# A change to a kernel

A Trainium2 kernel in raw Bass for eight cores. Each change is traced through the code before it is run; then its result is given, and at the end why.

## The inputs

From the reference program:

~~~python
D_MODEL = 1024
BATCH = 4
SEQ = 8192
DEPTH = 2
DEC_BATCH = 8
DEC_SEQ = 32
PAST_LEN = 1024
CHUNK = 64
EPS = 1e-6
N_HEADS = 16
N_KV_HEADS = 2
GROUP = N_HEADS // N_KV_HEADS
HEAD_DIM = 64
WINDOW = 128
WINDOW_CHUNKS = WINDOW // CHUNK
ATTN_WIDTH = N_HEADS * HEAD_DIM
KV_WIDTH = N_KV_HEADS * HEAD_DIM
POOL_WINDOWS = (2, 4, 8, 16)
POOL_GROUPS = 4
POOL_GROUP_WIDTH = D_MODEL // 8
POOL_WIDTH = POOL_GROUPS * POOL_GROUP_WIDTH
POOL_STATE = 16 - 1
SGU_LEN = 128
SGU_GROUPS = 4
SGU_GROUP_WIDTH = D_MODEL // 8
SGU_WIDTH = SGU_GROUPS * SGU_GROUP_WIDTH
N_BRANCH = 3
Q_END = ATTN_WIDTH
K_END = Q_END + KV_WIDTH
V_END = K_END + KV_WIDTH
POOL_END = V_END + POOL_WIDTH
SU_END = POOL_END + SGU_WIDTH
SV_END = SU_END + SGU_WIDTH
N_IN = SV_END + N_BRANCH * D_MODEL
IN_SPLITS = (Q_END, K_END, V_END, POOL_END, SU_END, SV_END)
D_FF = 2816
CONV_W = 3
kernel_name = "chunk_causal_hybrid_gated_encoder_step"
def setup_inputs(seed: int = 0) -> dict:
    key = jax.random.key(seed)
    ks = jax.random.split(key, 28)
    def nrm(k, shape, scale):
        return jax.random.normal(k, shape, jnp.float32) * scale
    win_cache = min(WINDOW, PAST_LEN)
    return {
        "x_prompt": nrm(ks[0], (BATCH, SEQ, D_MODEL), 1.0),
        "x_sample": nrm(ks[1], (DEC_BATCH, DEC_SEQ, D_MODEL), 1.0),
        "c_prompt": nrm(ks[2], (BATCH, D_MODEL), 1.0),
        "c_sample": nrm(ks[3], (DEC_BATCH, D_MODEL), 1.0),
        "cache_k_win": nrm(ks[4], (DEPTH, DEC_BATCH, win_cache, N_KV_HEADS, HEAD_DIM), 1.0),
        "cache_v_win": nrm(ks[5], (DEPTH, DEC_BATCH, win_cache, N_KV_HEADS, HEAD_DIM), 1.0),
        "state_pool": nrm(ks[6], (DEPTH, DEC_BATCH, POOL_STATE, POOL_WIDTH), 1.0),
        "state_ffn_conv": nrm(ks[7], (DEPTH, DEC_BATCH, CONV_W - 1, D_FF), 1.0),
        "norm1_g": 1.0 + nrm(ks[8], (DEPTH, D_MODEL), 0.05),
        "norm2_g": 1.0 + nrm(ks[9], (DEPTH, D_MODEL), 0.05),
        "w_ada": nrm(ks[10], (DEPTH, D_MODEL, 6 * D_MODEL), 0.5 * D_MODEL ** -0.5),
        "b_ada": nrm(ks[11], (DEPTH, 6 * D_MODEL), 0.02),
        "w_in": nrm(ks[12], (DEPTH, D_MODEL, N_IN), D_MODEL ** -0.5),
        "attn_sink": nrm(ks[13], (DEPTH, N_HEADS), 0.5),
        "w_o_attn": nrm(ks[14], (DEPTH, ATTN_WIDTH, D_MODEL), ATTN_WIDTH ** -0.5),
        "pool_w": nrm(ks[15], (DEPTH, POOL_GROUPS, POOL_GROUP_WIDTH, POOL_GROUP_WIDTH), POOL_GROUP_WIDTH ** -0.5),
        "pool_scale": 1.0 + nrm(ks[16], (DEPTH, POOL_WIDTH), 0.1),
        "w_o_pool": nrm(ks[17], (DEPTH, POOL_WIDTH, D_MODEL), POOL_WIDTH ** -0.5),
        "sgu_norm_g": 1.0 + nrm(ks[18], (DEPTH, SGU_WIDTH), 0.05),
        "sgu_w": nrm(ks[19], (DEPTH, SGU_GROUPS, SGU_LEN, SGU_LEN), SGU_LEN ** -0.5),
        "sgu_b": 1.0 + nrm(ks[20], (DEPTH, SGU_GROUPS, SGU_LEN), 0.1),
        "w_o_sgu": nrm(ks[21], (DEPTH, SGU_WIDTH, D_MODEL), SGU_WIDTH ** -0.5),
        "w_out": nrm(ks[22], (DEPTH, D_MODEL, D_MODEL), D_MODEL ** -0.5),
        "ffn_w_up": nrm(ks[23], (DEPTH, D_MODEL, 2 * D_FF), D_MODEL ** -0.5),
        "ffn_conv_w": nrm(ks[24], (DEPTH, CONV_W, D_FF), CONV_W ** -0.5),
        "ffn_conv_b": nrm(ks[25], (DEPTH, D_FF), 0.02),
        "ffn_w_down": nrm(ks[26], (DEPTH, D_FF, D_MODEL), D_FF ** -0.5),
        "final_norm_g": 1.0 + nrm(ks[27], (D_MODEL,), 0.05),
    }
~~~

## The kernel

This version passes the check below. Parts that the changes do not touch are left out, as marked.

~~~python
import numpy as np
from contextlib import ExitStack
import concourse.bass as bass
import concourse.mybir as mybir
from concourse.bass_utils import run_bass_kernel_spmd
F32 = mybir.dt.float32
BF16 = mybir.dt.bfloat16
AF = mybir.ActivationFunctionType
ALU = mybir.AluOpType
D = 1024
KT = 8
DFF = 2816
FT = 22
EPS = 1e-6
HALO = 384
HALF = 4096
NTOK = HALO + HALF
NTILES = 9
NBUF = 4
S_N1G, S_N2G, S_PSC, S_CW, S_CB, S_BADA, S_SINK, S_SNG, S_SGB = 0, 8, 16, 20, 86, 108, 156, 172, 176
NS = 688
KINDS = ([("sv", 0, 4096), ("q", 0, 4096), ("q", 1, 4096), ("kv", 0, 2048), ("pu", 0, 4096), ("su", 0, 4096)]
         + [("gate", i, 3072) for i in range(8)] + [("wo", i, 4096) for i in range(4)] + [("wout", i, 4096) for i in range(2)]
         + [("up", i, 4096) for i in range(11)] + [("down", i, 2816) for i in range(8)])
ROW = {k[:2]: n for n, k in enumerate(KINDS)}
WIDTH = {k[:2]: k[2] for k in KINDS}
ITEMS = [(0, 0)]
for _t in range(1, NTILES):
    ITEMS += [(_t, 0), (_t - 1, 1)]
ITEMS.append((NTILES - 1, 1))
NI = len(ITEMS)
# ... lines 32 to 39 left out
class Banks:
    def __init__(self):
        self.full = [Sig("full%d" % b) for b in range(8)]
        self.free = [Sig("free%d" % b) for b in range(8)]
        self.again()
    def again(self):
        self.turn, self.bank, self.before, self.tenants, self.now = 0, {}, {}, [[] for _ in range(8)], [None] * 8
    def take(self, key, b=None, wide=1):
        if b is None:
            b = self.turn % 8
            self.turn += 1
        self.bank[key] = b
        self.before[key] = [k for k in self.now[b:b + wide] if k is not None]
# ... lines 53 to 64 left out
    def then_inc(self, sig, key, by=1):
        if sig.name[:4] == "free":
            self.lets[key] = self.lets.get(key, 0) + 1
        else:
            sig.up(key, by)
        if self.raw is not None:
            self.raw.then_inc(sig.h, by)
# ... lines 72 to 74 left out
    def wait_ge(self, sig, key):
        if self.raw is None:
            return
        v = sig.at[key]
        if self.met.get(sig.name, 0) < v:
            self.met[sig.name] = v
            self.raw.wait_ge(sig.h, v)
    def matmul(self, out, l, r, start, stop):
        return Ins(self.raw and self.raw.matmul(out, lhsT=l, rhs=r, start=start, stop=stop), self.lets)
    def activation(self, **kw):
        return Ins(self.raw and self.raw.activation(**kw), self.lets)
# ... lines 86 to 99 left out
class Seg:
    def __init__(self, kind, c0, n, r):
        self.kind, self.c0, self.n, self.r = kind, c0, n, r
        self.cs = slice(c0, c0 + n)
def prompt_cols(t):
    return HALO if t == 0 else 512
# ... lines 106 to 112 stand in the diff
    return out + ([Seg("S", HALO, 32, 1)] if t == 0 else [])
def span(i, what):
    return slice(first(i, what), cols(ITEMS[i][0]))
def blocks(i):
    t = ITEMS[i][0]
    out = [(c // 128, c, 128) for c in range(first(i, "mix"), prompt_cols(t), 128)]
    return out + ([(HALO // 128, HALO, 32)] if t == 0 else [])
def key_blocks(i):
    t = ITEMS[i][0]
# ... lines 122 to 127 stand in the diff
    if i == 0 and kind == "up":
        return 1, g
    if i == 1 and (kind, g) == ("gate", 0):
        return 1, 11
    return None
def build_program():
    nc = bass.Bass("TRN2", target_bir_lowering=False)
    st = ExitStack()
    def din(name, shape):
        return nc.dram_tensor(name, list(shape), F32, kind="ExternalInput").ap()
    def dout(name, shape):
        return nc.dram_tensor(name, list(shape), F32, kind="ExternalOutput").ap()
    xTp = din("xTp", [D, NTOK])
    xTs = din("xTs", [D, 32])
    cT_d = din("cT", [128, KT, 2])
# ... lines 143 to 146 left out
    fng_d = din("fng", [128, KT])
# ... lines 148 to 173 left out
    XT = [sb("xT%d" % i, [128, KT, 512], F32) for i in range(3)]
    HT = [sb("hT%d" % i, [128, KT, 512], BF16) for i in range(2)]
    qT = sb("qT", [128, KT, 512], BF16)
    yaT = sb("yaT", [128, KT, 512], BF16)
# ... lines 178 to 191 left out
    vn = sb("vn", [128, 4, 512], BF16)
# ... lines 193 to 195 left out
    acc = [sb("acc%d" % i, [128, 512], F32) for i in range(4)]
# ... lines 197 to 200 left out
    fng = sb("fng", [128, KT], F32)
# ... lines 202 to 208 left out
    cT = sb("cT", [128, KT, 2], F32)
    scT = sb("scT", [128, KT, 2], BF16)
    modT = [sb("modT%d" % l, [128, 48, 2], F32) for l in range(2)]
    s1 = [sb("s1_%d" % l, [128, KT, 2], F32) for l in range(2)]
    s2 = [sb("s2_%d" % l, [128, KT, 2], F32) for l in range(2)]
    g1h = [sb("g1h_%d" % l, [128, KT, 2], F32) for l in range(2)]
    es = [sb("es%d" % l, [128, 16], F32) for l in range(2)]
    ss4 = sb("ss4", [128, 8], F32)
# ... lines 217 to 223 left out
    psum = st.enter_context(nc.psum_tensor("ps", [128, 8, 512], F32))
    sguw_f = acc[0][:, :].rearrange("p (g i) -> p g i", g=4)
    sgumask = acc[1][:, 0:128]
    ps = Banks()
# ... lines 228 to 233 left out
    SC, SQ, RSTD, H, RS, SSQ, LN, AB, ACC0, GELU, PUIN, ES = [Sig(n) for n in (
        "silu_c", "squares", "rstd", "h", "rs4", "ss4", "act_step", "ab", "acc0", "gelu_a", "pool_state_in", "exp_sink")]
    INIT, MOD, NT, FIN, SQF, DT, VN, SS0, PU, SGU, PM, M, APV, ACC, ROWS, STEP = [Sig(n) for n in (
        "constants", "mod", "norm_tmp", "y_rows", "squares_f", "d", "vn", "ss4_zero", "pool_kept", "sgu", "p_masked",
        "merged", "a_kept", "acc", "rows", "dve_step")]
    signals = (W + XIN + OUT + ps.full + ps.free + [LD, LDS, LDG, LDC, SGW, SNGR, YOUT, SC, SQ, RSTD, H, RS, SSQ, LN, AB, ACC0, GELU, PUIN,
# ... lines 240 to 242 left out
    def evicted(key):
        return ps.free[ps.bank[key]], key
    groups = [("ada", 0, g) for g in range(4)]
    def queue(i, kind, n):
        for g in range(n):
            groups.append((i, kind, g))
# ... lines 249 to 256 stand in the diff
            for d2 in range(2):
                groups.append((i, "gate", 2 * m + d2))
# ... lines 259 to 264 stand in the diff
        queue(i, "up", 11)
        queue(i, "down", 8)
    place = {key: n for n, key in enumerate(groups)}
    used = {}
    def pe_program(e):
        def bank(key, b=None, wide=1):
            b = ps.take(key, b, wide)
            for k in ps.before[key]:
                e.wait_ge(*evicted(k))
            return psum[:, b, :], ps.full[b]
        def group(key, k):
            n = place[key]
            e.wait_ge(W[n % NBUF], n)
            return wbuf[n % NBUF][:, 0:WIDTH[key[1:]]].rearrange("p (k c) -> p k c", k=k)
        def done(gkey, said):
            used[place[gkey]] = said
            after = ada_after(*gkey)
            if after:
                mod_group(*after)
        def mod_group(l, g):
# ... lines 285 to 287 left out
            wv = wbuf[n % NBUF][:].rearrange("p (k c) -> p k c", k=8)
            pb, full = bank(key)
            e.wait_ge(SC, 0)
            for f4 in range(4):
                for k in range(KT):
# ... lines 293 to 302 stand in the diff
                    e.wait_ge(SQF, (i, k))
                    src = G if i < NI - 1 else HT[0]
                else:
                    e.wait_ge(SQ, (i, w, k))
                    src = HT[i % 2]
                ins = e.matmul(pb[:, cs], ones_bf[:], src[:, k, cs], k == 0, k == KT - 1)
            ins.then_inc(full, key)
        def proj(i, key, wv, col0, what, w):
            pb, full = bank(key)
            cs = span(i, what)
            for k in range(KT):
                e.wait_ge(H, (i, w, k))
                ins = e.matmul(pb[:, cs], wv[:, k, col0:col0 + 128], HT[i % 2][:, k, cs], k == 0, k == KT - 1)
            ins.then_inc(full, key)
            return full, key
        def rows(i, key, c0, n, wv, cs):
            pb, full = bank(key)
            for k in range(KT):
# ... lines 321 to 337 stand in the diff
                        said = proj(j, (j, "q", gq * 4 + f4), wv, f4 * 128, "mix", 1)
                    done((j, "q", gq), said)
            if j >= 1:
                norm(j - 1, 2)
            if j >= 2 and ITEMS[j - 2][1] == 1:
                norm(j - 2, "f")
            if j < NI:
                wv = group((j, "kv", 0), 8)
                said = proj(j, (j, "k"), wv, 0, "in", 1)
                pb, full = bank((j, "v"))
                for b in key_blocks(j):
                    for k in range(KT):
                        ins = e.matmul(pb[:, b * 128:(b + 1) * 128], HT[j % 2][:, k, b * 128:(b + 1) * 128], wv[:, k, 128:256],
                                       k == 0, k == KT - 1)
                ins.then_inc(full, (j, "v"))
                said = full, (j, "v")
                if sample or last:
                    said = rows(j, (j, "kvrows"), HALO if sample else nP - 128, 32 if sample else 128, wv, slice(0, 256))
                done((j, "kv", 0), said)
                wv = group((j, "pu", 0), 8)
                for g4 in range(4):
                    said = proj(j, (j, "pu", g4), wv, g4 * 128, "in", 1)
                if sample or last:
                    said = rows(j, (j, "purows"), HALO if sample else nP - 32, 32, wv, slice(0, 512))
                done((j, "pu", 0), said)
                wv = group((j, "su", 0), 8)
                for g4 in range(4):
                    said = proj(j, (j, "su", g4), wv, g4 * 128, "mix", 1)
                done((j, "su", 0), said)
        def pool_map(j, gi, b=None):
            t, l = ITEMS[j]
            cs = span(j, "mix")
            e.wait_ge(LDG, "all")
            pb, full = bank((j, "pool", gi), b)
            e.wait_ge(DT, (j, gi))
            if t == 0:
                e.wait_ge(DT, (j, "s", gi))
            e.matmul(pb[:, cs], poolw[l][:, gi, :], dT[:, gi, cs], True, True).then_inc(full, (j, "pool", gi))
        def gate_sum(j, g4, b=None):
            l = ITEMS[j][1]
            e.wait_ge(INIT, ("sguw", 1))
            e.wait_ge(VN, (j, blocks(j)[-1][0]))
            pb, full = bank((j, "sgu", g4), b)
            for b, c0, n in blocks(j):
                ins = e.matmul(pb[:, c0:c0 + n], vn[0:n, b, g4 * 128:(g4 + 1) * 128], sguw[l][0:n, g4, 0:n], True, True)
            ins.then_inc(full, (j, "sgu", g4))
# ... lines 384 to 389 stand in the diff
                    for br in range(3):
                        said = proj(i, (i, "gate", br, dt_), wv, br * 128, "mix", 1)
                    done((i, "gate", dt_), said)
                if m == 0:
                    e.wait_ge(*evicted((i, "pool", 3)))
                    e.wait_ge(SGU, (i, 3))
                    e.wait_ge(*evicted((i, "t", len(steps(i)) - 1)))
                wb = group((i, "wo", m), 1)[:, 0, :]
# ... lines 398 to 400 left out
                for d2 in range(2):
                    dt_ = 2 * m + d2
                    for what, wk, src, nk in (("oa", wa, yaT, 8), ("op", wp, dT, 4), ("og", wg, uuT, 4)):
                        pb, full = bank((i, what, dt_))
                        for k in range(nk):
                            ins = e.matmul(pb[:, cs], wk[:, k, d2 * 128:(d2 + 1) * 128], src[:, k, cs], k == 0, k == nk - 1)
                        ins.then_inc(full, (i, what, dt_))
# ... lines 408 to 413 stand in the diff
                    dt_ = gq * 4 + f4
                    pb, full = bank((i, "out", dt_))
                    for k in range(KT):
                        e.wait_ge(M, (i, k))
                        ins = e.matmul(pb[:, cs], wv[:, k, f4 * 128:(f4 + 1) * 128], qT[:, k, cs], k == 0, k == KT - 1)
                    ins.then_inc(full, (i, "out", dt_))
# ... lines 420 to 425 stand in the diff
                    proj(i, (i, "a", 2 * j + fi), wv, fi * 128, "ff", 2)
                    said = proj(i, (i, "b", 2 * j + fi), wv, 256 + fi * 128, "ff", 2)
# ... lines 428 to 438 stand in the diff
            done((i, "down", dt_), (full, (i, "down", dt_)))
        def scores(j, r):
            t, l = ITEMS[j]
            c0, nq, hh = steps(j)[r]
            sb_ = [bank((j, "s", r, g), 2 * g, 2) for g in range(2)]
            for kb in range(2):
                for g in range(2):
                    rows_ = slice(64 * g, 64 * g + 64)
                    if nq == 128:
                        kk, nk = KK[l][rows_, c0 + 128 * kb:c0 + 128 * kb + 128], 128
                    elif kb == 0:
# ... lines 450 to 452 left out
                    ins = e.matmul(psum[0:nk, 2 * g + kb, 0:4 * nq], kk, qT[rows_, 4 * hh:4 * hh + 4, c0:c0 + nq], True, True)
                    if kb == 1:
                        ins.then_inc(sb_[g][1], (j, "s", r, g))
        def values(j, r):
            t, l = ITEMS[j]
            c0, nq, hh = steps(j)[r]
            _, full = bank((j, "o", r), 4, 2)
            for g in range(2):
                e.wait_ge(PM, (j, r, g))
                for x in range(4):
                    for kb in range(2):
                        if nq == 128:
                            vv, nk = VV[l][:, c0 // 128 + kb, g, 0:65], 128
                        elif kb == 0:
                            vv, nk = VVc[l][:, g, 0:65], 128
                        else:
                            vv, nk = VVs[:, g, 0:65], 32
                        ins = e.matmul(psum[0:nq, 4 + g, 65 * x:65 * x + 65], P[g][0:nk, 512 * kb + x * nq:512 * kb + (x + 1) * nq], vv,
                                       kb == 0, kb == 1)
# ... lines 472 to 478 stand in the diff
            ins.then_inc(full, (j, "t", r))
        def both(i):
            j = i + 1
            n = len(steps(j)) if j < NI else 0
# ... lines 483 to 486 left out
                if ITEMS[j][0] == 0:
                    e.wait_ge(*evicted((j, "kvrows")))
                e.wait_ge(LDG, "all")
                e.wait_ge(INIT, "rest")
# ... lines 491 to 514 stand in the diff
            gate_sum(0, g4)
        both(-1)
        for i in range(NI):
            merge(i)
            project(i + 1)
            up(i)
            both(i)
        norm(NI - 1, "f")
    outs = []
    for j in range(NI + 1):
        if j < NI and ITEMS[j][0] in (0, NTILES - 1):
            outs += [(j, what) for what in (["osgu"] if ITEMS[j][0] == 0 else []) + ["kvrows", "purows"]]
        if j and ITEMS[j - 1][0] in (0, NTILES - 1):
            outs += [(j - 1, "arows", g) for g in range(11)]
    ROWSLOT = {key: n % 2 for n, key in enumerate(outs)}
    def act_program(e):
        def psum_of(key):
            b = ps.bank[key]
            e.wait_ge(ps.full[b], key)
            return psum[:, b, :], ps.free[b]
        def x_ready(i, w, k):
# ... lines 536 to 538 left out
            elif l == 0:
                e.wait_ge(XIN[t % 3], t)
            else:
                e.wait_ge(*evicted((IDX[t, 0], "down", k)))
        def square(i, w, k):
            cs = span(i, "in" if w == 1 else "ff")
            x_ready(i, w, k)
            e.activation(out=HT[i % 2][:, k, cs], in_=XT[ITEMS[i][0] % 3][:, k, cs], func=AF.Square).then_inc(SQ, (i, w, k))
        def root(i, w):
            cs = span(i, {1: "in", 2: "ff", "f": "y"}[w])
            r, key = rstd[w == 2], (i, "n", w)
            pb, free = psum_of(key)
            done = [f for f in range(i - 2 if w == 1 else i) if ITEMS[f][1] == 1]
            if w != 2 and done:
                e.wait_ge(FIN, (done[-1], 7))
            e.activation(out=r[:, cs], in_=pb[:, cs], func=AF.Ln, bias=epsb[:, 0:1], scale=1.0 / D).then_inc(free, key)
            e.wait_ge(free, key)
            e.activation(out=r[:, cs], in_=r[:, cs], func=AF.Exp, scale=-0.5).then_inc(RSTD, (i, w))
        def shift(i, w, k):
            l = ITEMS[i][1]
            e.wait_ge(MOD, (l, "A" if w == 1 else "B"))
            e.wait_ge(NT, (i, w, k))
            for sg in segs(i, "in" if w == 1 else "ff"):
                ins = e.activation(out=HT[i % 2][:, k, sg.cs], in_=acc[k % 4][:, sg.cs], func=AF.Identity,
                                   bias=modT[l][:, (0 if w == 1 else 24) + k, sg.r:sg.r + 1])
            ins.then_inc(H, (i, w, k))
        def project(j):
            if j < NI:
                t, l = ITEMS[j]
# ... lines 568 to 583 stand in the diff
                    pb, free = psum_of((j, "q", f))
                    e.activation(out=qT[:, f, cs], in_=pb[:, cs], func=AF.Copy, scale=0.125).then_inc(free, (j, "q", f))
                e.wait_ge(SSQ, (j, places[-1][0]))
                e.activation(out=rs4[:, 0:4], in_=ss4[:, 0:4], func=AF.Ln, bias=epsb[:, 0:1], scale=1.0 / 512).then_inc(LN, (j, "rs"))
                e.wait_ge(LN, (j, "rs"))
                e.activation(out=rs4[:, 0:4], in_=rs4[:, 0:4], func=AF.Exp, scale=-0.5).then_inc(RS, j)
            if j >= 1:
                root(j - 1, 2)
            if j >= 2 and ITEMS[j - 2][1] == 1:
                root(j - 2, "f")
# ... lines 594 to 602 left out
            for s in range(4):
                if j >= 1:
                    shift(j - 1, 2, 2 * s)
                    shift(j - 1, 2, 2 * s + 1)
                if j < NI:
                    pb, free = psum_of((j, "pu", s))
                    ki = first(j, "in")
                    ins = e.activation(out=puTb[:, s, 16 + ki:16 + nP], in_=pb[:, ki:nP], func=AF.Copy)
                    if sample:
                        ins = e.activation(out=puTs[l][:, s, 16:48], in_=pb[:, HALO:HALO + 32], func=AF.Copy)
                    ins.then_inc(free, (j, "pu", s))
            if j < NI:
                for g4 in range(4):
                    pb, free = psum_of((j, "su", g4))
                    e.activation(out=uuT[:, g4, cs], in_=pb[:, cs], func=AF.Gelu_apprx_tanh).then_inc(free, (j, "su", g4))
        def pooled(j, gi):
            l = ITEMS[j][1]
            cs = span(j, "mix")
            pb, free = psum_of((j, "pool", gi))
            e.activation(out=dT[:, gi, cs], in_=pb[:, cs], func=AF.Copy, scale=sm[l][:, S_PSC + gi:S_PSC + gi + 1]).then_inc(
                free, (j, "pool", gi))
        def merge(i):
            cs = span(i, "mix")
            if i == NI - 2:
                for k in range(KT):
                    square(NI - 1, 1, k)
            for m in range(4):
                for dt_ in (2 * m, 2 * m + 1):
# ... lines 631 to 645 stand in the diff
            cb = sm[l][:, S_CB:S_CB + 22]
            parts = segs(i, "ff")
            soon = t in (0, NTILES - 1)
            def gelu(f):
                for sg in parts:
                    e.wait_ge(ACC, (i, f, sg.kind))
                    ins = e.activation(out=acc[f % 4][:, sg.cs], in_=acc[f % 4][:, sg.cs], func=AF.Gelu_apprx_tanh, bias=cb[:, f:f + 1])
                ins.then_inc(GELU, (i, f))
            e.wait_ge(M, (i, 7))
            if i + 1 < NI:
                e.wait_ge(VN, (i + 1, blocks(i + 1)[-1][0]))
            for f in range(FT):
                if f >= 2:
                    e.wait_ge(ACC, (i, f - 2, parts[-1].kind))
                if f >= 4:
                    e.wait_ge(*evicted((i, "b", f - 4)))
                pa, free = psum_of((i, "a", f))
                if f == 0 and t:
                    e.wait_ge(APV, (IDX[t - 1, l], FT - 1))
                for sg in parts:
                    a0 = 0 if sg.kind == "P" else 388
                    if sg.kind == "S":
                        e.wait_ge(LDS, "all")
                    prev = aprev[l] if sg.kind == "P" else aprev_s[l]
                    e.activation(out=ab[f % 2][:, a0:a0 + 2], in_=prev[:, f, :], func=AF.Copy).then_inc(LN, (i, f, sg.kind))
# ... lines 671 to 674 left out
                    else:
                        ins.then_inc(AB, (i, f, sg.kind))
                        e.wait_ge(AB, (i, f, sg.kind))
                    e.activation(out=acc[f % 4][:, sg.cs], in_=ab[f % 2][:, a0:a0 + sg.n], func=AF.Copy,
                                 scale=cw[:, f, 0:1]).then_inc(ACC0, (i, f, sg.kind))
                if soon:
                    gelu(f)
                elif f >= 1:
# ... lines 683 to 685 left out
        def exps(j, r):
            c0, nq, hh = steps(j)[r]
            for g in range(2):
                key = (j, "s", r, g)
                b = ps.bank[key]
                e.wait_ge(ps.full[b], key)
                if r:
                    e.wait_ge(ps.full[4], (j, "o", r - 1))
# ... lines 694 to 698 left out
                ins.then_inc(ps.free[b], key)
        def turned(j, r):
            c0, nq, hh = steps(j)[r]
            pb, free = psum_of((j, "t", r))
            e.activation(out=yaT[:, 4 * hh:4 * hh + 4, c0:c0 + nq], in_=pb[:, 0:4 * nq].rearrange("p (x q) -> p x q", x=4),
                         func=AF.Copy).then_inc(free, (j, "t", r))
        def both(i):
            j = i + 1
            n = len(steps(j)) if j < NI else 0
            left = list(range(KT)) if i + 2 < NI - 1 else []
            for r in range(max(n, 8 if i >= 0 else 0)):
                if r < n:
                    exps(j, r)
                if n and i >= 0 and r < 4:
# ... lines 713 to 724 stand in the diff
        e.activation(out=scT[:], in_=cT[:], func=AF.Silu).then_inc(SC, 0)
        for l in range(2):
            e.activation(out=es[l][:], in_=sm[l][:, S_SINK:S_SINK + 16], func=AF.Exp).then_inc(ES, l)
        e.wait_ge(INIT, "ones")
        for k in range(KT):
            square(0, 1, k)
        root(0, 1)
        for k in range(KT):
            shift(0, 1, k)
# ... lines 734 to 742 left out
        root(NI - 1, "f")
    def dve_program(e):
# ... lines 745 to 749 left out
        def psum_of(key):
            b = ps.bank[key]
            e.wait_ge(ps.full[b], key)
            return psum[:, b, :], ps.free[b]
        def scaled(i, w, k):
            t, l = ITEMS[i]
            e.wait_ge(RSTD, (i, w))
            if k >= 4:
                e.wait_ge(H, (i, w, k - 4))
            for sg in segs(i, "in" if w == 1 else "ff"):
                ins = e.scalar_tensor_tensor(out=acc[k % 4][:, sg.cs], in0=XT[t % 3][:, k, sg.cs], scalar=(s1 if w == 1 else s2)[l][:, k, sg.r:sg.r + 1],
                                             in1=rstd[w == 2][:, sg.cs], op0=ALU.mult, op1=ALU.mult)
            ins.then_inc(NT, (i, w, k))
        def squares_f(i):
# ... lines 764 to 767 left out
            for k in range(KT):
                e.wait_ge(*evicted((i, "down", k)))
                e.tensor_tensor(out=out[:, k, cs], in0=XT[t % 3][:, k, cs], in1=XT[t % 3][:, k, cs], op=ALU.mult).then_inc(SQF, (i, k))
        def final(i):
            t, cs = ITEMS[i][0], span(i, "y")
            e.wait_ge(RSTD, (i, "f"))
            for k in range(KT):
# ... lines 775 to 781 left out
        def leave(key, n, width):
            pb, free = psum_of(key)
            slot = row_slot(key)
            e.tensor_copy(out=slot[0:n, 0:width], in_=pb[0:n, 0:width]).then_inc(free, key)
        def mod(l, g):
            pb, free = psum_of(("ada", l, g))
# ... lines 788 to 803 left out
        def after(i, kind, g):
            m = ada_after(i, kind, g)
            if m:
                mod(*m)
        def windows(key, buf, n, c0, lo, head):
            for gi, w in enumerate((2, 4, 8, 16)):
                u = cur = buf[:, gi, :]
                at, width, turn = lo, 1, 0
                while width < w:
                    nb = wtmp[turn]
                    turn ^= 1
# ... lines 815 to 818 left out
                ins = e.scalar_tensor_tensor(out=dT[:, gi, c0 + lo:c0 + n], in0=cur[:, 16 + lo:16 + n], scalar=1.0 / w, in1=u[:, 16 + lo:16 + n],
                                             op0=ALU.mult, op1=ALU.subtract)
                if head:
                    tb = wtmp[turn]
                    settle(ins)
                    settle(e.tensor_tensor(out=tb[:, 0:16], in0=cur[:, 16:32], in1=poolinv[:, gi, :], op=ALU.mult))
                    ins = e.tensor_tensor(out=dT[:, gi, c0:c0 + 16], in0=tb[:, 0:16], in1=u[:, 16:32], op=ALU.subtract)
                ins.then_inc(DT, key + (gi,))
                e.wait_ge(DT, key + (gi,))
        def zero_sums(j):
            if j:
                e.wait_ge(RS, j - 1)
            e.memset(ss4[:], 0.0).then_inc(SS0, j)
        def project(j):
            if j >= 2 and ITEMS[j - 2][1] == 1:
                squares_f(j - 2)
            if j < NI:
                t, l = ITEMS[j]
                nP, sample, last = prompt_cols(t), t == 0, t == NTILES - 1
# ... lines 838 to 849 left out
                for b, c0, n in blocks(j):
                    e.tensor_scalar(out=vn[0:n, b, :], in0=acc[b][0:n, :], scalar1=rs4[0:n, b:b + 1], scalar2=None,
                                    op0=ALU.mult).then_inc(VN, (j, b))
                if sample:
                    slot = row_slot((j, "osgu"))
                    b = blocks(j)[-1][0]
                    e.wait_ge(SNGR, l)
                    e.scalar_tensor_tensor(out=slot[0:32, :], in0=acc[b][0:32, :], scalar=rs4[0:32, b:b + 1], in1=sngr[:, :], op0=ALU.mult,
                                           op1=ALU.mult).then_inc(ROWS, (j, "osgu"))
                    e.wait_ge(ROWS, (j, "osgu"))
                e.wait_ge(VN, (j, blocks(j)[-1][0]))
            if j >= 1:
                for k in range(KT):
                    scaled(j - 1, 2, k)
            if j < NI:
                pb, free = psum_of((j, "k"))
                ki = first(j, "in")
                ins = e.tensor_copy(out=KK[l][:, 128 + ki:128 + nP], in_=pb[:, ki:nP])
                if sample:
                    ins = e.tensor_copy(out=KKs[:], in_=pb[:, HALO:HALO + 32])
                ins.then_inc(free, (j, "k"))
                pb, free = psum_of((j, "v"))
# ... lines 872 to 874 left out
                if sample or last:
                    pb, free = psum_of((j, "kvrows"))
# ... lines 877 to 882 left out
                e.wait_ge(*evicted((j, "pu", 3)))
# ... lines 884 to 888 left out
                windows((j,), puTb, nP, 0, first(j, "mix"), t == 1)
                if sample:
                    windows((j, "s"), puTs[l], 32, HALO, 0, False)
            if j >= 2 and ITEMS[j - 2][1] == 1:
                final(j - 2)
        def gate_sum(j, g4):
            t, l = ITEMS[j]
            sgb = sm[l][:, S_SGB:S_SGB + 512].rearrange("p (g i) -> p g i", g=4)
            cs = span(j, "mix")
            pb, free = psum_of((j, "sgu", g4))
            gain = sm[l][:, S_SNG + g4:S_SNG + g4 + 1]
            out = acc[g4]
            sg = segs(j, "mix")[0]
            nblk = sg.n // 128
            ins = e.scalar_tensor_tensor(out=out[:, sg.cs].rearrange("p (b i) -> p b i", i=128), in0=pb[:, sg.cs].rearrange("p (b i) -> p b i", i=128),
                                         scalar=gain, in1=sgb[:, g4, :].unsqueeze(1).to_broadcast([128, nblk, 128]), op0=ALU.mult, op1=ALU.add)
            if t == 0:
                ins = e.scalar_tensor_tensor(out=out[:, HALO:HALO + 32], in0=pb[:, HALO:HALO + 32], scalar=gain, in1=sgb[:, g4, 0:32],
                                             op0=ALU.mult, op1=ALU.add)
            ins.then_inc(free, (j, "sgu", g4))
            e.wait_ge(free, (j, "sgu", g4))
            e.wait_ge(*evicted((j, "su", g4)))
            e.tensor_tensor(out=uuT[:, g4, cs], in0=out[:, cs], in1=uuT[:, g4, cs], op=ALU.mult).then_inc(SGU, (j, g4))
# ... lines 912 to 917 stand in the diff
                for dt_ in (2 * m, 2 * m + 1):
                    t1, t2 = ab[0], ab[1]
                    if dt_:
                        e.wait_ge(M, (i, dt_ - 1))
                    for what, br, out in (("oa", 0, t1), ("op", 1, t2)):
                        pb, free = psum_of((i, what, dt_))
                        e.wait_ge(*evicted((i, "gate", br, dt_)))
                        e.scalar_tensor_tensor(out=out[:, cs], in0=G[:, 8 * br + dt_, cs], scalar=1.0, in1=pb[:, cs], op0=ALU.add,
                                               op1=ALU.mult).then_inc(free, (i, what, dt_))
                    e.wait_ge(free, (i, "op", dt_))
                    settle(e.tensor_tensor(out=t1[:, cs], in0=t1[:, cs], in1=t2[:, cs], op=ALU.add))
                    pb, free = psum_of((i, "og", dt_))
                    e.wait_ge(*evicted((i, "gate", 2, dt_)))
                    e.scalar_tensor_tensor(out=t2[:, cs], in0=G[:, 16 + dt_, cs], scalar=1.0, in1=pb[:, cs], op0=ALU.add,
# ... lines 932 to 945 stand in the diff
                    ins = e.scalar_tensor_tensor(out=XT[t % 3][:, dt_, sg.cs], in0=pb[:, sg.cs], scalar=g1h[l][:, dt_, sg.r:sg.r + 1],
                                                 in1=XT[t % 3][:, dt_, sg.cs], op0=ALU.mult, op1=ALU.add)
                ins.then_inc(free, (i, "out", dt_))
        def up(i):
            t, l = ITEMS[i]
            cw = sm[l][:, S_CW:S_CW + 66].rearrange("p (f j) -> p f j", j=3)
            cs, parts, soon = span(i, "ff"), segs(i, "ff"), t in (0, NTILES - 1)
            def times_b(f):
                pb, free = psum_of((i, "b", f))
                e.wait_ge(GELU, (i, f))
                e.tensor_tensor(out=G[:, f, cs], in0=acc[f % 4][:, cs], in1=pb[:, cs], op=ALU.mult).then_inc(free, (i, "b", f))
            for f in range(FT):
                for sg in parts:
                    a = ab[f % 2][:, (0 if sg.kind == "P" else 388):]
                    av = acc[f % 4][:, sg.cs]
                    e.wait_ge(ACC0, (i, f, sg.kind))
                    if sg.kind == "P":
# ... lines 963 to 968 left out
                    e.scalar_tensor_tensor(out=av, in0=a[:, 2:2 + sg.n], scalar=cw[:, f, 2:3], in1=av, op0=ALU.mult,
                                           op1=ALU.add).then_inc(ACC, (i, f, sg.kind))
                if soon:
                    times_b(f)
                elif f >= 1:
# ... lines 974 to 980 left out
        def mask(j, r):
            c0, nq, hh = steps(j)[r]
# ... lines 983 to 992 left out
                ins.then_inc(PM, (j, r, g))
        def divide(j, r):
            l = ITEMS[j][1]
            c0, nq, hh = steps(j)[r]
# ... lines 997 to 1003 stand in the diff
            settle(e.tensor_tensor(out=dv, in0=o[:, :, :, 64], in1=ev, op=ALU.add))
            settle(e.reciprocal(den[r % 2][0:nq, :], den[r % 2][0:nq, :]))
            e.tensor_tensor(out=yn[r % 2][0:nq, :].rearrange("p (x g d) -> p g x d", x=4, g=2), in0=o[:, :, :, 0:64],
                            in1=dv.unsqueeze(3).to_broadcast([nq, 2, 4, 64]), op=ALU.mult).then_inc(ps.free[4], key)
        def both(i):
            j = i + 1
            n = len(steps(j)) if j < NI else 0
            for r in range(max(n, 8 if i >= 0 else 0)):
                if r < n:
                    mask(j, r)
                if n and i >= 0 and 4 <= r < 8:
                    gate_sum(j, r - 4)
                if i >= 0 and r < 8:
                    t, l = ITEMS[i]
                    pb, free = psum_of((i, "down", r))
                    for sg in segs(i, "ff"):
                        ins = e.scalar_tensor_tensor(out=XT[t % 3][:, r, sg.cs], in0=pb[:, sg.cs], scalar=modT[l][:, 40 + r, sg.r:sg.r + 1],
                                                     in1=XT[t % 3][:, r, sg.cs], op0=ALU.mult, op1=ALU.add)
                    ins.then_inc(free, (i, "down", r))
# ... lines 1023 to 1047 left out
        for k in range(KT):
            scaled(0, 1, k)
        zero_sums(0)
        project(0)
        for g4 in range(4):
            gate_sum(0, g4)
# ... lines 1054 to 1082 left out
    def sp_program(e):
        xview = xTp.rearrange("(k p) t -> p k t", p=128)
        def load_x(t):
            if t == 0:
                e.dma_start(out=XT[0][:, :, 0:HALO], in_=xview[:, :, 0:HALO]).then_inc(XIN[0], "halo", 16)
                e.dma_start(out=XT[0][:, :, HALO:HALO + 32], in_=xTs.rearrange("(k p) t -> p k t", p=128)).then_inc(XIN[0], 0, 16)
            else:
                c0 = HALO + (t - 1) * 512
                e.dma_start(out=XT[t % 3][:, :, 0:512], in_=xview[:, :, c0:c0 + 512]).then_inc(XIN[t % 3], t, 16)
        def store_y(i):
            t = ITEMS[i][0]
            e.wait_ge(FIN, (i, 7))
            if t == 0:
                e.dma_start(out=ysT_d.rearrange("(k p) t -> p k t", p=128), in_=XT[0][:, :, HALO:HALO + 32]).then_inc(YOUT, t, 16)
            else:
                c0 = (t - 1) * 512
                e.dma_start(out=yT_d.rearrange("(k p) t -> p k t", p=128)[:, :, c0:c0 + 512], in_=XT[t % 3][:, :, 0:512]).then_inc(
                    YOUT, t, 16)
        def store(key):
            j, what = key[0], key[1]
            t, l = ITEMS[j]
            slot, o = rowb[outs.index(key) % 2], OUT[outs.index(key) % 2]
            if what == "osgu":
# ... lines 1106 to 1109 left out
            if what == "kvrows":
# ... lines 1111 to 1113 left out
            elif what == "purows":
# ... lines 1115 to 1139 left out
        for key in outs:
# ... lines 1141 to 1144 left out
        for j in range(1, NI + 1):
# ... lines 1146 to 1148 left out
            if j >= 2 and ITEMS[j - 2][1] == 1:
                t = ITEMS[j - 2][0]
                store_y(j - 2)
                if t + 3 < NTILES:
# ... lines 1153 to 1158 left out
        e.wait_ge(YOUT, NTILES - 1)
# ... lines 1160 to 1162 left out
    def walk(raws):
        ps.again()
# ... lines 1165 to 1169 left out
    ps.count(lets)
    ps.again()
# ... lines 1172 to 1186 left out
def _weights(inp):
# ... lines 1188 to 1190 left out
    for l in range(2):
# ... lines 1192 to 1201 left out
        for kind, i, width in KINDS:
            if kind == "q":
                w = _km(wq[:, i * 512:(i + 1) * 512], 8, 512)
            elif kind == "kv":
                w = _km(w_in[:, 1024:1280], 8, 256)
            elif kind in ("pu", "su", "sv"):
                c0 = {"pu": 1280, "su": 1792, "sv": 2304}[kind]
                w = _km(w_in[:, c0:c0 + 512], 8, 512)
            elif kind == "gate":
                w = _km(np.concatenate([w_in[:, 2816 + 1024 * br + 128 * i:2816 + 1024 * br + 128 * (i + 1)] for br in range(3)], axis=1), 8, 384)
            elif kind == "wo":
                cs = slice(i * 256, (i + 1) * 256)
                w = np.concatenate([_km(woa[:, cs], 8, 256), _km(wop[:, cs], 4, 256), _km(wos[:, cs], 4, 256)], axis=1)
            elif kind == "wout":
                w = _km(wout[:, i * 512:(i + 1) * 512], 8, 512)
            elif kind == "up":
# ... lines 1218 to 1220 left out
            wl[l, ROW[kind, i], :, 0:width] = w
# ... lines 1222 to 1330 left out
~~~

## The check

Each version is built for the chip and then run in the instruction-level simulator with its race detector on. The run must end, and the outputs must be finite and agree with the reference within bounds. A version can fail by a data race, a semaphore race, a deadlock, NaN or inf, wrong values, a read of memory that it has not written, or a refusal by the build. The simulator fills memory that was never written with NaN and refuses most reads of bytes that still belong to an earlier tile.

## Change 1, to the kernel above

~~~diff
--- before.py
+++ after.py
@@ -106,7 +106,10 @@
 def cols(t):
     return HALO + 32 if t == 0 else 512
 def first(i, what):
-    return 0
+    t, l = ITEMS[i]
+    if t:
+        return 0
+    return {"in": (0, 128), "mix": (128, 256), "ff": (128, HALO - 32), "y": (HALO, HALO)}[what][l]
 def segs(i, what):
     t, c0 = ITEMS[i][0], first(i, what)
     out = [Seg("P", c0, prompt_cols(t) - c0, 0)]
@@ -122,6 +125,10 @@
     return range(first(i, "in") // 128, prompt_cols(t) // 128)
 def steps(i):
     return [(c0, n, hh) for _, c0, n in blocks(i) for hh in range(2)]
+def early(j, m):
+    if j == NI - 1:
+        return range(8) if m == 2 else range(0)
+    return (range(0, 3), range(3, 6), range(6, 8), range(0))[m]
 def ada_after(i, kind, g):
     if i == 0 and kind == "gate":
         return 0, 4 + g
@@ -249,8 +256,9 @@
             if ada_after(i, kind, g):
                 groups.append(("ada",) + ada_after(i, kind, g))
     def queue_in(i):
-        for kind, n in (("sv", 1), ("q", 2), ("kv", 1), ("pu", 1), ("su", 1)):
+        for kind, n in (("q", 2), ("kv", 1), ("pu", 1), ("su", 1)):
             queue(i, kind, n)
+    queue(0, "sv", 1)
     queue_in(0)
     for i in range(NI):
         for m in range(4):
@@ -259,6 +267,8 @@
                 if ada_after(i, "gate", 2 * m + d2):
                     groups.append(("ada",) + ada_after(i, "gate", 2 * m + d2))
             groups.append((i, "wo", m))
+        if i + 1 < NI:
+            queue(i + 1, "sv", 1)
         queue(i, "wout", 2)
         if i + 1 < NI:
             queue_in(i + 1)
@@ -293,10 +303,10 @@
                     ins = e.matmul(pb[:, 2 * f4:2 * f4 + 2], wv[:, k, f4 * 128:(f4 + 1) * 128], scT[:, k, :], k == 0, k == KT - 1)
             ins.then_inc(full, key)
             used[place[key]] = (full, key)
-        def norm(i, w):
+        def norm(i, w, b=None):
             what = {1: "in", 2: "ff", "f": "y"}[w]
             key, cs = (i, "n", w), span(i, what)
-            pb, full = bank(key)
+            pb, full = bank(key, b)
             e.wait_ge(INIT, "ones")
             for k in range(KT):
                 if w == "f":
@@ -321,17 +331,18 @@
                 ins = e.matmul(pb[0:n, 0:cs.stop - cs.start], HT[i % 2][:, k, c0:c0 + n], wv[:, k, cs], k == 0, k == KT - 1)
             ins.then_inc(full, key)
             return full, key
+        def gate_rows(j):
+            wv = group((j, "sv", 0), 8)
+            for k in range(KT):
+                e.wait_ge(H, (j, 1, k))
+            for b, c0, n in blocks(j):
+                said = rows(j, (j, "sv", b), c0, n, wv, slice(0, 512))
+            done((j, "sv", 0), said)
         def project(j):
             if j < NI:
                 t, l = ITEMS[j]
                 sample, last = t == 0, t == NTILES - 1
                 nP = prompt_cols(t)
-                wv = group((j, "sv", 0), 8)
-                for k in range(KT):
-                    e.wait_ge(H, (j, 1, k))
-                for b, c0, n in blocks(j):
-                    said = rows(j, (j, "sv", b), c0, n, wv, slice(0, 512))
-                done((j, "sv", 0), said)
                 for gq in range(2):
                     wv = group((j, "q", gq), 8)
                     for f4 in range(4):
@@ -384,6 +395,7 @@
         def merge(i):
             l = ITEMS[i][1]
             cs = span(i, "mix")
+            ps.turn = 1
             for m in range(4):
                 for dt_ in (2 * m, 2 * m + 1):
                     wv = group((i, "gate", dt_), 8)
@@ -408,6 +420,8 @@
                 done((i, "wo", m), (full, (i, "og", 2 * m + 1)))
                 if i == NI - 2 and m == 1:
                     norm(NI - 1, 1)
+            if i + 1 < NI:
+                gate_rows(i + 1)
             for gq in range(2):
                 wv = group((i, "wout", gq), 8)
                 for f4 in range(4):
@@ -420,6 +434,7 @@
                 done((i, "wout", gq), (full, (i, "out", dt_)))
         def up(i):
             t, l = ITEMS[i]
+            ps.turn = 8 - (55 if t in (0, NTILES - 1) else 44) % 8
             for j in range(11):
                 wv = group((i, "up", j), 8)
                 for fi in range(2):
@@ -428,11 +443,15 @@
                 if t in (0, NTILES - 1):
                     said = rows(i, (i, "arows", j), HALO if t == 0 else 480, 32, wv, slice(0, 256))
                 done((i, "up", j), said)
-        def down(i, dt_):
+        def down(i, dt_, between):
             wv = group((i, "down", dt_), FT)
-            pb, full = bank((i, "down", dt_), 6)
+            pb, full = bank((i, "down", dt_), 7)
             cs = span(i, "ff")
             for f in range(FT):
+                if f == 11 and between and dt_ < 4:
+                    pool_map(i + 1, dt_, 4)
+                elif f == 11 and between:
+                    gate_sum(i + 1, dt_ - 4, 4)
                 e.wait_ge(*evicted((i, "b", f)))
                 ins = e.matmul(pb[:, cs], wv[:, f, :], G[:, f, cs], f == 0, f == FT - 1)
             ins.then_inc(full, (i, "down", dt_))
@@ -472,7 +491,7 @@
             ins.then_inc(full, (j, "o", r))
         def turn(j, r):
             c0, nq, hh = steps(j)[r]
-            pb, full = bank((j, "t", r), 7)
+            pb, full = bank((j, "t", r), 6)
             e.wait_ge(*evicted((j, "o", r)))
             for x in range(4):
                 ins = e.matmul(pb[:, x * nq:(x + 1) * nq], yn[r % 2][0:nq, 128 * x:128 * x + 128], ident[0:nq, 0:nq], True, True)
@@ -491,24 +510,20 @@
             for r in range(max(n, 8 if i >= 0 else 0)):
                 if r < n:
                     scores(j, r)
-                if n and i >= 0 and r < 8:
-                    if r < 4:
-                        pool_map(j, r, 7)
-                    else:
-                        gate_sum(j, r - 4, 7)
                 if i >= 0 and r < 8:
-                    down(i, r)
+                    down(i, r, n)
                 if r < n:
                     values(j, r)
                 if 1 <= r <= n:
                     turn(j, r - 1)
+            if i + 2 < NI - 1:
+                norm(i + 2, 1, 0)
             if n and n == max(n, 8 if i >= 0 else 0):
                 turn(j, n - 1)
-            if i + 2 < NI - 1:
-                norm(i + 2, 1)
         for g in range(4):
             mod_group(0, g)
         norm(0, 1)
+        gate_rows(0)
         project(0)
         for g4 in range(4):
             pool_map(0, g4)
@@ -568,16 +583,14 @@
                 nP, sample = prompt_cols(t), t == 0
                 e.wait_ge(SS0, j)
             places = blocks(j) if j < NI else []
-            for s in range(4):
-                if j >= 1:
-                    square(j - 1, 2, 2 * s)
-                    square(j - 1, 2, 2 * s + 1)
-                if s < len(places):
-                    b, c0, n = places[s]
-                    pb, free = psum_of((j, "sv", b))
-                    e.activation(out=acc[b][0:n, :], in_=pb[0:n, :], func=AF.Gelu_apprx_tanh).then_inc(free, (j, "sv", b))
-                    e.wait_ge(free, (j, "sv", b))
-                    e.activation(out=vn[0:n, b, :], in_=acc[b][0:n, :], func=AF.Square, accum_out=ss4[0:n, b:b + 1]).then_inc(SSQ, (j, b))
+            for b, c0, n in places:
+                pb, free = psum_of((j, "sv", b))
+                e.activation(out=acc[b][0:n, :], in_=pb[0:n, :], func=AF.Gelu_apprx_tanh).then_inc(free, (j, "sv", b))
+                e.wait_ge(free, (j, "sv", b))
+                e.activation(out=vn[0:n, b, :], in_=acc[b][0:n, :], func=AF.Square, accum_out=ss4[0:n, b:b + 1]).then_inc(SSQ, (j, b))
+            if j >= 1:
+                for k in range(KT):
+                    square(j - 1, 2, k)
             if j < NI:
                 cs = span(j, "mix")
                 for f in range(KT):
@@ -631,15 +644,11 @@
                     for br in range(3):
                         pb, free = psum_of((i, "gate", br, dt_))
                         e.activation(out=G[:, 8 * br + dt_, cs], in_=pb[:, cs], func=AF.Tanh, scale=0.5).then_inc(free, (i, "gate", br, dt_))
-                if i == NI - 2:
-                    if m == 1:
-                        root(NI - 1, 1)
-                    if m > 1:
-                        for k in range(4 * m - 8, 4 * m - 4):
-                            shift(NI - 1, 1, k)
-                elif i + 1 < NI:
-                    shift(i + 1, 1, 2 * m)
-                    shift(i + 1, 1, 2 * m + 1)
+                if i == NI - 2 and m == 1:
+                    root(NI - 1, 1)
+                if i + 1 < NI:
+                    for k in early(i + 1, m):
+                        shift(i + 1, 1, k)
         def up(i):
             t, l = ITEMS[i]
             cw = sm[l][:, S_CW:S_CW + 66].rearrange("p (f j) -> p f j", j=3)
@@ -713,12 +722,12 @@
                     pooled(j, r)
                 if 1 <= r <= n:
                     turned(j, r - 1)
-                if left:
+                while left and left[0] < (r if i == 0 else 2 * r):
                     square(i + 2, 1, left.pop(0))
+            for k in left:
+                square(i + 2, 1, k)
             if n and n == max(n, 8 if i >= 0 else 0):
                 turned(j, n - 1)
-            for k in left:
-                square(i + 2, 1, k)
             if i + 2 < NI - 1:
                 root(i + 2, 1)
         e.wait_ge(LD, "all")
@@ -912,6 +921,8 @@
         def merge(i):
             t, l = ITEMS[i]
             cs = span(i, "mix")
+            if i + 1 < NI:
+                zero_sums(i + 1)
             for m in range(4):
                 for dt_ in (2 * m, 2 * m + 1):
                     after(i, "gate", dt_)
@@ -932,14 +943,9 @@
                                            op1=ALU.mult).then_inc(free, (i, "og", dt_))
                     e.wait_ge(free, (i, "og", dt_))
                     e.tensor_tensor(out=qT[:, dt_, cs], in0=t1[:, cs], in1=t2[:, cs], op=ALU.add).then_inc(M, (i, dt_))
-                if i == NI - 2 and m > 1:
-                    for k in range(4 * m - 8, 4 * m - 4):
-                        scaled(NI - 1, 1, k)
-                if i + 2 < NI:
-                    scaled(i + 1, 1, 2 * m)
-                    scaled(i + 1, 1, 2 * m + 1)
-            if i + 1 < NI:
-                zero_sums(i + 1)
+                if i + 1 < NI:
+                    for k in early(i + 1, m):
+                        scaled(i + 1, 1, k)
             for dt_ in range(KT):
                 pb, free = psum_of((i, "out", dt_))
                 for sg in segs(i, "mix"):
@@ -997,7 +1003,7 @@
             key = (j, "o", r)
             e.wait_ge(ps.full[4], key)
             if r >= 2:
-                e.wait_ge(ps.full[7], (j, "t", r - 2))
+                e.wait_ge(ps.full[6], (j, "t", r - 2))
             o = psum[0:nq, 4:6, 0:260].rearrange("p g (x c) -> p g x c", c=65)
             dv = den[r % 2][0:nq, :].rearrange("p (g x) -> p g x", g=2)
             ev = es[l][0:nq, :].rearrange("p (g h x) -> p g h x", g=2, h=2)[:, :, hh, :]
~~~

### Trace

1. Hunks in order.
 - `first`: tile 0 now starts at a column that depends on layer and stage.
 - `early`: chunks k handled per m.
 - `queue_in` and `queue(i + 1, "sv", 1)`: sv weights now stream before wout.
 - `norm(…, b)`: optional fixed bank.
 - `gate_rows`: sv matmuls leave `project`.
 - `merge` on PE: `ps.turn = 1`, plus `gate_rows(i + 1)` before wout.
 - `up`: `ps.turn` reset.
 - `down`: bank 7, pool and gate matmuls at f == 11 on bank 4.
 - `turn`: bank 6.
 - `both` on PE: norm on bank 0, before the last turn.
 - ACT: sv before squares; `early` shifts; squares in `both` rescheduled.
 - DVE: `zero_sums` at the head of merge; `early` scaled; `divide` waits `ps.full[6]`.

2. Column ranges. ITEMS begins (0,0), (1,0), (0,1), (2,0). Item 0 gets in 0, mix 128, ff 128, y 384; item 2 gets in 128, mix 256, ff 352, y 384. Does item 2 read columns that item 0 left stale? Item 0's wout and down update XT from 128, and item 2's squares start at 128. Item 0's attention at c0 = 128 reads KK columns 128 to 383; `KK[l][:, 128 + ki:128 + nP]` with ki = 0 writes 128 to 511. Item 2 at c0 = 256 reads KK 256 to 511, and ki = 128 writes from 256. VV is indexed 2 and 3 there, and `key_blocks` yields b = 1, 2 for the prompt. Its eviction is left out.

3. Are the discarded values harmless? Item 0's convolution at 128 and 129 takes `aprev` instead of true neighbours. Those columns reach layer 1 only as keys 128 and 129, inside the block of queries 256 to 383. The kept layer-1 results begin at 384. They need feed-forward `a` values at 382 and 383, whose queries lie in chunk 320 to 383; a window of two chunks before that starts at 192. The gate block 256 to 383 needs layer-0 outputs from 256. Layer 1's start at 352 spoils 352 and 353 only. Pool windows of 16 at 382 reach 367. The mask itself is left out, but the margin covers the stated window.

4. Unwritten reads. `blocks(0)` gives b = 1, 2 and 3 (32 rows). Column 0 of ss4 is never accumulated, but `e.memset(ss4[:], 0.0)` writes all of it, so `Ln(0 + EPS)` is finite. vn, uuT, qT, dT and G are produced and consumed over the same `mix`, `ff` or `y` span. `windows` takes lo = 128, with puTb written from 16 + 0; for item 2 lo = 256 with data from 144, more than 15 columns ahead. The inner window lines are left out.

5. Weight order. The list after the ada groups is sv(0), q, q, kv, pu, su. PE runs `mod_group`, `norm(0, 1)`, `gate_rows(0)`, `project(0)`. Per item the list is gate, gate, wo four times, sv(i+1), wout twice, then q onward, up, down. PE does merge, with `gate_rows` before wout, then project, up, both. Each `group` call meets its own place, and `done` for sv still records its use.

6. gate_rows and ss4. Can ACT stall on a late zero? `zero_sums(i + 1)` now heads the DVE merge and waits `RS` of i, raised in ACT's previous project. ACT's `SS0` wait therefore does not depend on the out evictions. PE issues sv, then out, then q; ACT evicts sv, squares on out evictions, then q; DVE evicts out. The three orders agree. A memset over ss4 while it is read? `RS` follows the Ln that reads it on the same engine.

7. acc and vn hazards. sv's Gelu writes acc[b]. Earlier readers are the shifts of item i+1. `gate_rows` waits `H` for every k, and ACT waits the sv bank's full count, so those reads are over. DVE uses ab, not acc, in the remaining merge work. vn's former readers are gate matmuls of item i in both(i-1), ahead of sv on PE; PSUM full counts follow matmul completion, which the Trainium skill's TensorE page puts in program order.

8. `early`. m = 0 takes k 0 to 2, m = 1 takes 3 to 5, m = 2 takes 6 and 7: all eight. DVE at k = 4 waits H 0, which ACT raised at m = 0. For item 17, PE's norm and ACT's root come at m == 1 and all eight chunks at m == 2, so RSTD precedes. ACT's m = 2 shifts wait for DVE after wo of m = 2; PE's wo needs gates already evicted and banks that DVE evicts in m = 1. No cycle.

9. Banks in both. Steady trip, n = 8. At r, PE does scores on 0 to 3, the first half of down on 7, pool r on 4, the second half, values on 4 and 5, turn r-1 on 6. Does `start` of the inserted matmul destroy down's sum? The PSUM page limits the clearing to the bank written; 4 is not 7. Pool r waits `evicted` of o(r-1), released by divide(r-1). That call's place in DVE's loop is left out; nothing printed makes it depend on pool r. `values` waits for pool r, evicted by ACT's `pooled`, which follows `exps(r)` and does not wait on values r. For r = 4 to 7, DVE's `gate_sum` runs after `mask(j, r)` and before the down eviction, while PE finishes the gate matmul before that down group. The order matches.

10. Short case j = 2: two blocks, n = 4. `between` is 4, truthy. At r = 4 turn 3 runs in the loop, and gate_sum 0 waits o(3). At i = 17 n = 0, so nothing is inserted. At i = -1 n = 6 without down.

11. norm on bank 0 before the last turn. It waits all SQ of i+2. ACT finishes the leftover squares before `turned(j, n - 1)`, so it does not wait on that turn first. For i = 0, square k of item 2 needs down k of item 0; `left[0] < r` issues k at r = k + 1 and k = 7 after the loop, each after DVE could evict it. HT[i % 2] is overwritten only after r ≥ 1, when `exps` has waited for o(r-1), behind all of up's matmuls. Then gates start at bank 1, and the eighth take meets bank 0 after `root`, which ACT runs before merge.

12. up turns. 55 takes from 1, or 44 from 4, end at bank 7. Item 0 adds eleven ada takes and ends elsewhere; `ps.before` still supplies the waits. `divide` follows turn to `ps.full[6]`, so yn stays guarded. The bank 5 tenant o is released through free[4], and the next user waits for it by key.

13. Weighing: no printed order forms a cycle and every moved write has a covering wait. The riskiest new access is the pool and gate result on bank 4, between two o tenants; `for k in ps.before[key]: e.wait_ge(*evicted(k))` closes it. Remaining doubt lies in the left-out window, mask and eviction lines under the new starts. The forecast is a pass.

Verdict before the run: it passes the check (chance of passing: 86 in 100).

### Result

The version passed the check. It also gave the right result on a Trainium2 chip.

## Why change 1 passed

A near version deadlocked:

~~~text
DeadlockException: Deadlock detected!
simulate(): machine quiescent with 5 timeline(s) still parked — deadlock:
  Core 0: DVE waits for ACT, ACT waits for DVE.
  Core 0: DVE is stuck at I-31131 (EventSemaphore, just before kernel.py:87): s_free0 (Sem117) is 33 and must be >= 34. ACT I-40683 (Activation, kernel.py:85) would add 1, but comes 4 instructions after I-40679, where ACT is stuck; 393 more instructions would add to it.
[cut]
~~~

From that version to this one:

~~~diff
--- before.py
+++ after.py
@@ -716,5 +716,4 @@
             n = len(steps(j)) if j < NI else 0
             left = list(range(KT)) if i + 2 < NI - 1 else []
-            size = max(n, 8 if i >= 0 else 0)
             for r in range(max(n, 8 if i >= 0 else 0)):
                 if r < n:
@@ -724,10 +723,10 @@
                 if 1 <= r <= n:
                     turned(j, r - 1)
-                for k in left[2 * r - 2:2 * r] if r else []:
-                    square(i + 2, 1, k)
+                while left and left[0] < (r if i == 0 else 2 * r):
+                    square(i + 2, 1, left.pop(0))
+            for k in left:
+                square(i + 2, 1, k)
             if n and n == max(n, 8 if i >= 0 else 0):
                 turned(j, n - 1)
-            for k in left[max(0, 2 * size - 2):]:
-                square(i + 2, 1, k)
             if i + 2 < NI - 1:
                 root(i + 2, 1)
~~~

The riskiest place is ACT's order in `both(0)`. Item 2 is tile 0's second layer, so `x_ready` makes its square k wait for `evicted((IDX[t, 0], "down", k))`, and those evictions happen in the same `both(0)`, one per r. DVE evicts down r after `mask(j, r)`, which needs ACT's `exps(j, r)`.

The near version issued `left[2 * r - 2:2 * r]`. At r = 2 that includes square 3, which waits for down 3. DVE reaches down 3 only after mask 3, whose exps stand behind square 3 on ACT. Recounting bank 0's tenants from the printed takes makes scores 3 of item 1 the 34th, which is the `must be >= 34` on s_free0.

The passing line `left[0] < (r if i == 0 else 2 * r)` issues square k at r = k + 1, when down k needs nothing later from ACT. For other i the squares read either an input tile or downs evicted in an earlier `both`, so 2 * r is safe.

Square 7 of item 2 is left for after the loop. It must precede `turned(j, n - 1)`, because PE runs `norm(i + 2, 1, 0)` before that turn; the opposite order would likely deadlock (not run).

The deciding rule comes from the code: each engine takes its program in order, so no wait may depend on later work of the same engine.

The trace in hindsight. Step 11 decided it: it ties square k of item 2 to down k of item 0, gives r = k + 1 and k = 7 after the loop, and places the leftovers before the last turn. Recounted: 55 takes from 1 and 44 from 4 both end at bank 7, and the eighth take of a merge meets bank 0 (in most items this is `op` of chunk 0, after six gate takes and `oa`).

Step 11 says the order is safe without following what issuing two squares per r for i = 0 would do.

Steps 2, 3, 4 and 9 rested partly on left-out lines: the V eviction, the attention mask, the inner window lines and the place of `divide`. The pass settles these for the simulator, and the chip's right result is separate evidence.

To carry over. When work for a later item is spread over a loop that several engines share, check for each trip whether its input is produced in the same loop, and whether that producer waits for something the issuing engine does only in a later trip. Run the odd first item separately, since its input may come from the loop itself.
